# Attention PV accumulation, its evacuation and gating, and the scratch buffers around them

A Trainium2 kernel in Tile, reviewed for correctness before it was run.

## The reference

~~~python
import math
import jax
import jax.numpy as jnp
from jax import lax
import numpy as np
D_MODEL = 1024
BATCH = 1
SEQ = 512
DEPTH = 2
CTX_LEN = 256
GRID_W = 64
HEAD_DIM = 64
MIX_W = D_MODEL
A_HEADS = D_MODEL // (4 * HEAD_DIM)
A_DK = HEAD_DIM // 2
A_DV = HEAD_DIM
A_W = A_HEADS * HEAD_DIM
B_HEADS = 3 * D_MODEL // (8 * HEAD_DIM)
B_KV_HEADS = 2
B_W = B_HEADS * HEAD_DIM
B_KV_W = B_KV_HEADS * HEAD_DIM
C_HEADS = 3 * D_MODEL // (8 * HEAD_DIM)
C_W = C_HEADS * HEAD_DIM
WIN_H = 8
WIN_W = 16
Q_BLOCK = 128
ROPE_THETA = 10000.0
EPS = 1e-6
SPLIT_SIZES = (A_W, A_W, A_W, A_W, B_W, B_KV_W, B_KV_W, B_W, C_W, C_W, C_W, C_W)
IN_W = sum(SPLIT_SIZES)
kernel_name = 'hybrid_diff_gqa_natten_prefix_dit'
def rms_norm(x, g):
    xf = x.astype(jnp.float32)
    y = xf * lax.rsqrt(jnp.mean(xf * xf, axis=-1, keepdims=True) + EPS)
    return (y * g.astype(jnp.float32)).astype(x.dtype)
def axial_rope(x, row, col):
    d = x.shape[-1]
    nf = d // 4
    inv = ROPE_THETA ** (-jnp.arange(nf, dtype=jnp.float32) / nf)
    ang = jnp.concatenate([row[:, None] * inv, col[:, None] * inv], axis=-1)
    shape = (1, x.shape[1]) + (1,) * (x.ndim - 3) + (d // 2,)
    cos = jnp.cos(ang).reshape(shape)
    sin = jnp.sin(ang).reshape(shape)
    xf = x.astype(jnp.float32)
    x1, x2 = xf[..., : d // 2], xf[..., d // 2:]
    return jnp.concatenate([x1 * cos - x2 * sin, x2 * cos + x1 * sin], axis=-1).astype(x.dtype)
def map_query_blocks(fn, q):
    b, s = q.shape[:2]
    nb = s // Q_BLOCK
    qb = jnp.moveaxis(q.reshape((b, nb, Q_BLOCK) + q.shape[2:]), 1, 0)
    out = lax.map(fn, qb)
    return jnp.moveaxis(out, 0, 1).reshape((b, s) + out.shape[3:])
def diff_attend(q, k, v, lam):
    s = jnp.einsum('bqhmd,bkhmd->bhmqk', q, k).astype(jnp.float32) * (q.shape[-1] ** -0.5)
    p = jax.nn.softmax(s, axis=-1)
    a = (p[:, :, 0] - lam * p[:, :, 1]).astype(v.dtype)
    return jnp.einsum('bhqk,bkhd->bqhd', a, v)
def gqa_attend(q, k, v):
    b, nq, h, d = q.shape
    kvh = k.shape[2]
    qg = q.reshape(b, nq, kvh, h // kvh, d)
    s = jnp.einsum('bqhgd,bkhd->bhgqk', qg, k).astype(jnp.float32) * (d ** -0.5)
    p = jax.nn.softmax(s, axis=-1).astype(v.dtype)
    o = jnp.einsum('bhgqk,bkhd->bqhgd', p, v)
    return o.reshape(b, nq, h * v.shape[-1])
def neighbourhood_attend(q, k, v, k_ctx, v_ctx, rpb, rows):
    b, s, h, d = q.shape
    kh = min(WIN_H, rows)
    kw = WIN_W
    scale = d ** -0.5
    qg = q.reshape(b, rows, GRID_W, h, d)
    kg = k.reshape(b, rows, GRID_W, h, d)
    vg = v.reshape(b, rows, GRID_W, h, d)
    r = jnp.arange(rows)
    cidx = jnp.arange(GRID_W)
    r0 = jnp.clip(r - kh // 2, 0, rows - kh)
    key_rows = r0[:, None] + jnp.arange(kh)
    k_blk = kg[:, key_rows]
    v_blk = vg[:, key_rows]
    c0 = jnp.clip(cidx - kw // 2, 0, GRID_W - kw)
    in_win = (cidx[None, :] >= c0[:, None]) & (cidx[None, :] < c0[:, None] + kw)
    dr = key_rows - r[:, None] + (WIN_H - 1)
    dc = jnp.clip(cidx[None, :] - cidx[:, None] + (WIN_W - 1), 0, 2 * WIN_W - 2)
    bias = rpb[:, dr[:, None, :, None], dc[None, :, None, :]]
    s_nb = jnp.einsum('brqhd,brkwhd->bhrqkw', qg, k_blk).astype(jnp.float32) * scale
    s_nb = s_nb + bias.astype(jnp.float32)[None]
    s_nb = jnp.where(in_win[:, None, :], s_nb, -jnp.inf)
    s_cx = jnp.einsum('brqhd,bchd->bhrqc', qg, k_ctx).astype(jnp.float32) * scale
    n_nb = kh * GRID_W
    sc = jnp.concatenate([s_nb.reshape(b, h, rows, GRID_W, n_nb), s_cx], axis=-1)
    p = jax.nn.softmax(sc, axis=-1).astype(v.dtype)
    p_nb = p[..., :n_nb].reshape(b, h, rows, GRID_W, kh, GRID_W)
    p_cx = p[..., n_nb:]
    o = jnp.einsum('bhrqkw,brkwhd->brqhd', p_nb, v_blk) + jnp.einsum('bhrqc,bchd->brqhd', p_cx, v_ctx)
    return o.reshape(b, s, h * d)
def split_proj(p):
    idx = np.cumsum(SPLIT_SIZES)[:-1].tolist()
    return jnp.split(p, idx, axis=-1)
def setup_inputs(seed: int = 0) -> dict:
    key = jax.random.key(seed)
    ks = jax.random.split(key, 22)
    nrm = jax.random.normal
    f32 = jnp.float32
    return {
        'x': nrm(ks[0], (BATCH, SEQ, D_MODEL), f32),
        'c': nrm(ks[1], (BATCH, D_MODEL), f32),
        'ctx': nrm(ks[2], (BATCH, CTX_LEN, D_MODEL), f32),
        'c_ctx': nrm(ks[3], (D_MODEL,), f32),
        'norm_g': 1.0 + 0.05 * nrm(ks[4], (DEPTH, D_MODEL), f32),
        'w_ada': nrm(ks[5], (DEPTH, D_MODEL, 3 * D_MODEL), f32) * (0.5 * D_MODEL ** -0.5),
        'b_ada': 0.01 * nrm(ks[6], (DEPTH, 3 * D_MODEL), f32),
        'w_in': nrm(ks[7], (DEPTH, D_MODEL, IN_W), f32) * (D_MODEL ** -0.5),
        'w_out': nrm(ks[8], (DEPTH, MIX_W, D_MODEL), f32) * (MIX_W ** -0.5),
        'diff_q_norm': 1.0 + 0.05 * nrm(ks[9], (DEPTH, A_DK), f32),
        'diff_k_norm': 1.0 + 0.05 * nrm(ks[10], (DEPTH, A_DK), f32),
        'lambda_q1': 0.1 * nrm(ks[11], (DEPTH, A_DK), f32),
        'lambda_k1': 0.1 * nrm(ks[12], (DEPTH, A_DK), f32),
        'lambda_q2': 0.1 * nrm(ks[13], (DEPTH, A_DK), f32),
        'lambda_k2': 0.1 * nrm(ks[14], (DEPTH, A_DK), f32),
        'diff_subln': 1.0 + 0.05 * nrm(ks[15], (DEPTH, A_DV), f32),
        'gqa_q_norm': 1.0 + 0.05 * nrm(ks[16], (DEPTH, HEAD_DIM), f32),
        'gqa_k_norm': 1.0 + 0.05 * nrm(ks[17], (DEPTH, HEAD_DIM), f32),
        'nat_q_norm': 1.0 + 0.05 * nrm(ks[18], (DEPTH, HEAD_DIM), f32),
        'nat_k_norm': 1.0 + 0.05 * nrm(ks[19], (DEPTH, HEAD_DIM), f32),
        'nat_rpb': 0.1 * nrm(ks[20], (DEPTH, C_HEADS, 2 * WIN_H - 1, 2 * WIN_W - 1), f32),
    }
def reference(x, c, ctx, c_ctx, norm_g, w_ada, b_ada, w_in, w_out, diff_q_norm, diff_k_norm,
              lambda_q1, lambda_k1, lambda_q2, lambda_k2, diff_subln, gqa_q_norm, gqa_k_norm,
              nat_q_norm, nat_k_norm, nat_rpb):
    b, s, _ = x.shape
    n_ctx = ctx.shape[1]
    rows = s // GRID_W
    t = jnp.arange(s)
    row = (t // GRID_W).astype(jnp.float32)
    col = (t % GRID_W).astype(jnp.float32)
    for l in range(DEPTH):
        lam_init = 0.8 - 0.6 * math.exp(-0.3 * l)
        sh, sc, gt = jnp.split(jax.nn.silu(c) @ w_ada[l] + b_ada[l], 3, axis=-1)
        sh_c, sc_c, gt_c = jnp.split(jax.nn.silu(c_ctx) @ w_ada[l] + b_ada[l], 3, axis=-1)
        h = rms_norm(x, norm_g[l]) * (1 + sc[:, None]) + sh[:, None]
        hc = rms_norm(ctx, norm_g[l]) * (1 + sc_c) + sh_c
        qa, ka, va, ga, qb, kb, vb, gb, qn, kn, vn, gn = split_proj(h @ w_in[l])
        qa_c, ka_c, va_c, ga_c, qb_c, kb_c, vb_c, gb_c, qn_c, kn_c, vn_c, gn_c = split_proj(hc @ w_in[l])
        lam = (jnp.exp(jnp.sum(lambda_q1[l] * lambda_k1[l])) - jnp.exp(jnp.sum(lambda_q2[l] * lambda_k2[l]))
               + lam_init).astype(jnp.float32)
        qa = axial_rope(rms_norm(qa.reshape(b, s, A_HEADS, 2, A_DK), diff_q_norm[l]), row, col)
        ka = axial_rope(rms_norm(ka.reshape(b, s, A_HEADS, 2, A_DK), diff_k_norm[l]), row, col)
        ka_c = rms_norm(ka_c.reshape(b, n_ctx, A_HEADS, 2, A_DK), diff_k_norm[l])
        va_c = va_c.reshape(b, n_ctx, A_HEADS, A_DV)
        ka_all = jnp.concatenate([ka, ka_c], axis=1)
        va_all = jnp.concatenate([va.reshape(b, s, A_HEADS, A_DV), va_c], axis=1)
        oa = map_query_blocks(lambda q_blk: diff_attend(q_blk, ka_all, va_all, lam), qa)
        ya = (rms_norm(oa, diff_subln[l]) * (1 - lam_init)).reshape(b, s, A_W) * jax.nn.silu(ga)
        qb = axial_rope(rms_norm(qb.reshape(b, s, B_HEADS, HEAD_DIM), gqa_q_norm[l]), row, col)
        kb = axial_rope(rms_norm(kb.reshape(b, s, B_KV_HEADS, HEAD_DIM), gqa_k_norm[l]), row, col)
        kb_c = rms_norm(kb_c.reshape(b, n_ctx, B_KV_HEADS, HEAD_DIM), gqa_k_norm[l])
        vb_c = vb_c.reshape(b, n_ctx, B_KV_HEADS, HEAD_DIM)
        kb_all = jnp.concatenate([kb, kb_c], axis=1)
        vb_all = jnp.concatenate([vb.reshape(b, s, B_KV_HEADS, HEAD_DIM), vb_c], axis=1)
        yb = map_query_blocks(lambda q_blk: gqa_attend(q_blk, kb_all, vb_all), qb) * jax.nn.silu(gb)
        qn = rms_norm(qn.reshape(b, s, C_HEADS, HEAD_DIM), nat_q_norm[l])
        kn = rms_norm(kn.reshape(b, s, C_HEADS, HEAD_DIM), nat_k_norm[l])
        kn_c = rms_norm(kn_c.reshape(b, n_ctx, C_HEADS, HEAD_DIM), nat_k_norm[l])
        vn_c = vn_c.reshape(b, n_ctx, C_HEADS, HEAD_DIM)
        yn = neighbourhood_attend(qn, kn, vn.reshape(b, s, C_HEADS, HEAD_DIM), kn_c, vn_c, nat_rpb[l], rows)
        yn = yn * jax.nn.silu(gn)
        y = jnp.concatenate([ya, yb, yn], axis=-1) @ w_out[l]
        if l < DEPTH - 1:
            qa_c = rms_norm(qa_c.reshape(b, n_ctx, A_HEADS, 2, A_DK), diff_q_norm[l])
            oa_c = diff_attend(qa_c, ka_c, va_c, lam)
            ya_c = (rms_norm(oa_c, diff_subln[l]) * (1 - lam_init)).reshape(b, n_ctx, A_W) * jax.nn.silu(ga_c)
            qb_c = rms_norm(qb_c.reshape(b, n_ctx, B_HEADS, HEAD_DIM), gqa_q_norm[l])
            yb_c = gqa_attend(qb_c, kb_c, vb_c) * jax.nn.silu(gb_c)
            qn_c = rms_norm(qn_c.reshape(b, n_ctx, C_HEADS, HEAD_DIM), nat_q_norm[l])
            yn_c = gqa_attend(qn_c, kn_c, vn_c) * jax.nn.silu(gn_c)
            ctx = ctx + gt_c * (jnp.concatenate([ya_c, yb_c, yn_c], axis=-1) @ w_out[l])
        x = x + gt[:, None] * y
    return x
_drawn_inputs = setup_inputs
def setup_inputs(seed=0):
    import zlib
    import numpy as np
    out = dict(_drawn_inputs(seed))
    spreads = {}
    factors = {'norm_g': 8.0,
     'b_ada': 8.0,
     'diff_q_norm': 8.0,
     'diff_k_norm': 8.0,
     'lambda_q1': 8.0,
     'lambda_k1': 8.0,
     'lambda_q2': 8.0,
     'lambda_k2': 8.0,
     'diff_subln': 8.0,
     'gqa_q_norm': 8.0,
     'gqa_k_norm': 8.0,
     'nat_q_norm': 8.0,
     'nat_k_norm': 8.0,
     'nat_rpb': 8.0}
    for name, (base, spread) in spreads.items():
        noise = np.random.default_rng([zlib.crc32(name.encode()), seed]).standard_normal(out[name].shape)
        drawn = base * np.exp(spread * noise) if base else spread * noise
        out[name] = jnp.asarray(drawn.astype(out[name].dtype))
    for name, factor in factors.items():
        out[name] = (out[name] * factor).astype(out[name].dtype)
    return out
~~~

## The kernel before

This version passed the check below.

Parts that the change does not touch are left out, as marked.

~~~python
import math
from contextlib import ExitStack
import concourse.bass as bass
import concourse.tile as tile
from concourse import mybir
from concourse.masks import make_identity
from concourse._compat import with_exitstack
F32 = mybir.dt.float32
F32R = mybir.dt.float32r
F16 = mybir.dt.float16
U32 = mybir.dt.uint32
I32 = mybir.dt.int32
AF = mybir.ActivationFunctionType
ALU = mybir.AluOpType
AX = mybir.AxisListType
PSUM = bass.MemoryType.PSUM
DRAM = bass.MemoryType.DRAM
EPS = 1e-6
LN_P = 15.0 * math.log(2.0)
QS = 2.0 ** -14
DEPTH = 2
D = 1024
KT = 8
NL = 512
NT = 768
RAWB = 3
HLB = 6
NSM = 512
BT = 6 * 256 + 6 * 192 + 256
REST = {"C": 7}
AK = [[6, 2, 0, 2], [0, 1, 0, 2]]
VSHARE = {"HA": (0, 1), "H": (0, 1), "G": (1, 1), "T": (1, 4), "HC": (1, 8)}
# ... lines 33 to 39 left out
class WStream:
    def __init__(self, nc, pool, pieces, share):
        self.share = share
        self.nc, self.pool, self.pieces = nc, pool, pieces
# ... lines 44 to 46 left out
    def _load(self):
        i = self.nload
        raw = self.pool.tile([128, 768], F32, tag="raw", bufs=RAWB, name="raw")
# ... lines 50 to 55 left out
    def _split(self):
# ... lines 57 to 59 left out
        if kind == "w":
            kts = self.pieces[i][2]
            hi = self.pool.tile([128, 768], F32R, tag="whi", bufs=HLB, name="whi")[:, : kts * n]
            lo = self.pool.tile([128, 768], F32R, tag="wlo", bufs=HLB, name="wlo")[:, : kts * n]
# ... lines 64 to 88 left out
def tile_hybrid_block(ctx: ExitStack, tc: tile.TileContext, xT_d, cT_d, ng_d, w_ada, bT_d, w_in, w_out,
                      small_d, rope_d, btab_d, out):
    nc = tc.nc
    pool = ctx.enter_context(tc.tile_pool(name="sb", bufs=1))
    psS = ctx.enter_context(tc.tile_pool(name="psS", bufs=2, space=PSUM))
    psP = ctx.enter_context(tc.tile_pool(name="psP", bufs=2, space=PSUM))
    psV = ctx.enter_context(tc.tile_pool(name="psV", bufs=2, space=PSUM))
    dram = ctx.enter_context(tc.tile_pool(name="dr", bufs=1, space=DRAM))
    V, A, G, PE, SP = nc.vector, nc.scalar, nc.gpsimd, nc.tensor, nc.sync
    share = Share(nc)
    def sb(shape, dt=F32, tag="", bufs=1):
        return pool.tile(shape, dt, tag=tag, bufs=bufs, name=tag)
# ... lines 101 to 118 left out
    o_d = [dram.tile([NT, D], F32, name=f"o_d{i}") for i in range(DEPTH)]
    g_d = [dram.tile([NT, D], F32, name=f"g_d{i}") for i in range(DEPTH)]
    part_d = dram.tile([128, KT, NT], F32, name="part_d")
    x1_d = dram.tile([128, KT, NL], F32, name="x1_d")
# ... lines 123 to 138 left out
    SW = (NL, NT - NL)
# ... lines 140 to 145 left out
    def new_mods(l):
        mods[l] = (sb([128, KT, 2], F32, "mA", 2), sb([128, KT, 2], F32, "mB", 2), sb([128, KT, 2], F32, "mG", 2))
    def ada_load(l, bs, spare=False):
        ts = []
        for b in bs:
# ... lines 151 to 160 left out
    def ada_pair(load):
# ... lines 162 to 164 left out
        ps = psV.tile([128, 512], F32, tag="pv", name="ada")
# ... lines 166 to 183 left out
    def ada_blocks(blocks):
        def load(l, b):
            ts = []
            for r in range(2):
                t = sb([128, 512], F32, "adw", 2).rearrange("p (k n) -> p k n", n=128)
                SP.dma_start(out=t, in_=w_ada[l, 512 * r:512 * r + 512, 128 * b:128 * b + 128].rearrange(
                    "(k p) n -> p k n", p=128))
                ts.append(t)
# ... lines 192 to 194 left out
        for i, (l, b) in enumerate(blocks):
# ... lines 196 to 198 left out
            ps = (psV if share.phase == "1" else psP).tile([128, 512], F32, tag="pv" if share.phase == "1" else "p",
                                                           name="ada")
            for r in range(2):
                for g in range(4):
                    PE.matmul(ps[32 * g:32 * g + 32, 0:128], lhsT=cS[:, 4 * r + g, :], rhs=ts[r][:, g, :],
                              start=(r == 0), stop=(r == 1), tile_position=(0, 32 * g))
            if i + 1 < len(blocks):
                nxt = prio(-100)(load)(*blocks[i + 1])
            t = sb([128, 128], F32, "adt", 1)
            V.tensor_copy(t, ps[:, 0:128])
            src = ps[:, 128:130]
            PE.matmul(src, lhsT=t, rhs=sel, start=True, stop=True)
            w, kt = divmod(b, 8)
            if w == 1:
# ... lines 213 to 218 left out
    def ada_step():
        st["done"] = st.get("done", -1) + 1
        next(st["ada"], None)
    CH = {
        "a0": ([(256, 384)], 384), "a1": ([(640, 128), (0, 256)], 384),
        "b0": ([(1408, 256)], 256), "b1": ([(1024, 384)], 384),
        "c0": ([(2432, 384)], 384), "c1": ([(2816, 384)], 384), "c2": ([(2048, 384)], 384),
        "ga": ([(768, 256)], 256), "gb": ([(1664, 384)], 384), "gn": ([(3200, 384)], 384),
    }
    FA = ["b0", "b1", "gb"]
    FB = ["c0", "c1", "c2", "gn"]
    FC = ["y", "o"]
    YE = 2
    F1 = ["a1", "ga"]
    ORDER = [c for c in ["a0"] + F1 + FA + FB + FC if c in CH]
    VCOL = {"a0": (256, 384), "a1": (0, 128), "b0": (128, 256), "c1": (0, 384)}
# ... lines 235 to 243 left out
    OKT = {"ab": [(0, 3), (3, 2)], "n": [(5, 3)]}
    pieces, pidx = [], {}
    for l in range(DEPTH):
        for c in ORDER:
            cols, n = CH[c]
            pidx[l, c] = []
            for q in range(4):
                srcs, off = [], 0
                for c0, w in cols:
                    srcs.append((w_in[l, 256 * q:256 * q + 256, c0:c0 + w].rearrange("(k p) n -> p k n", p=128),
                                 off, w))
                    off += w
                pidx[l, c].append(len(pieces))
                pieces.append(("w", n, 2, srcs) + ((v_norm(l, c, q),) if c in VCOL else ()))
        for part in ("ab", "n"):
            for oc in range(4):
                pidx[l, part, oc] = []
                for k0, nk in OKT[part]:
                    src = w_out[l, 128 * k0:128 * k0 + 128 * nk, 256 * oc:256 * oc + 256].rearrange(
                        "(k p) n -> p k n", p=128)
                    pidx[l, part, oc].append(len(pieces))
                    pieces.append(("w", 256, nk, [(src, 0, 256)]))
    W = WStream(nc, pool, pieces, share)
    lc = {}
    def pow2(dst, src):
        V.tensor_single_scalar(dst.bitcast(U32), src.bitcast(U32), 0x7F800000, op=ALU.bitwise_and)
    def layer_consts(l):
        sm = sb([128, NSM], F32, "tA", 1)
        SP.dma_start(out=sm, in_=small_d[l:l + 1, :].broadcast_to([128, NSM]))
        rp = sb([128, 384], F32, "xn", 5).rearrange("p (j d) -> p j d", d=96)
        SP.dma_start(out=rp, in_=rope_d)
        dq, dk, gq, gk, nq, nk = (sm[:, a:b] for a, b in
                                  ((0, 32), (32, 64), (64, 128), (128, 192), (192, 256), (256, 320)))
        lq1, lk1, lq2, lk2 = (sm[:, 320 + 32 * i:352 + 32 * i] for i in range(4))
        sub = sm[:, 448:512]
        c = {}
        gn = sb([128, 64], F32, "gnk")
        V.tensor_tensor(out=gn, in0=nq, in1=nk, op=ALU.mult)
        mx = sb([128, 8], F32, "gmx")
        for i, g in enumerate((dq, dk, gq, gk, gn)):
            V.tensor_reduce(out=mx[:, i:i + 1], in_=g, axis=AX.X, op=ALU.max, apply_absolute_value=True)
        pw = sb([128, 8], F32, "gpw")
        pow2(pw[:, 0:5], mx[:, 0:5])
        V.tensor_single_scalar(pw[:, 0:5], pw[:, 0:5], 1.0, op=ALU.max)
        ip = sb([128, 8], F32, "gip")
        V.reciprocal(ip[:, 0:5], pw[:, 0:5])
        sc = sb([128, 8], F32, "gsc", 2)
        V.tensor_scalar(out=sc[:, 0:2], in0=pw[:, 0:4:2], scalar1=2.0 ** -26, scalar2=None, op0=ALU.mult)
        V.tensor_tensor(out=sc[:, 0:2], in0=sc[:, 0:2], in1=pw[:, 1:4:2], op=ALU.mult)
        V.tensor_scalar(out=sc[:, 1:2], in0=sc[:, 1:2], scalar1=2.0, scalar2=None, op0=ALU.mult)
        V.tensor_scalar(out=sc[:, 2:3], in0=pw[:, 4:5], scalar1=2.0 ** -25, scalar2=None, op0=ALU.mult)
        V.tensor_scalar(out=sc[:, 3:6], in0=sc[:, 0:3], scalar1=-1.0, scalar2=None, op0=ALU.mult)
        V.reciprocal(sc[:, 6:7], sc[:, 2:3])
        c["sc"] = {"A": sc[:, 0:1], "B": sc[:, 1:2], "C": sc[:, 2:3]}
        c["nsc"] = {"A": sc[:, 3:4], "B": sc[:, 4:5], "C": sc[:, 5:6]}
# ... lines 299 to 308 left out
        for grp, d, off in (("A", 32, 0), ("B", 64, 32)):
            h = d // 2
            cos, sin = rp[:, :, off:off + h], rp[:, :, off + h:off + d]
            for w in "qk":
                g = c["g"][grp + w]
                t1 = sb([128, 4, d], F32, f"t1{grp}{w}")
                t2 = sb([128, 4, d], F32, f"t2{grp}{w}")
                g1 = g[:, 0:h].unsqueeze(1).to_broadcast([128, 4, h])
                g2 = g[:, h:d].unsqueeze(1).to_broadcast([128, 4, h])
                G.tensor_tensor(out=t1[:, :, 0:h], in0=cos, in1=g1, op=ALU.mult)
                G.tensor_tensor(out=t1[:, :, h:d], in0=cos, in1=g2, op=ALU.mult)
# ... lines 320 to 325 left out
        for i, (a, b) in enumerate(((lq1, lk1), (lq2, lk2))):
            V.tensor_tensor(out=lt, in0=a, in1=b, op=ALU.mult)
            V.tensor_reduce(out=lm[:, i:i + 1], in_=lt, axis=AX.X, op=ALU.add)
        A.activation(out=lm[:, 2:4], in_=lm[:, 0:2], func=AF.Exp)
        V.tensor_tensor(out=lm[:, 4:5], in0=lm[:, 3:4], in1=lm[:, 2:3], op=ALU.subtract)
        V.tensor_scalar(out=lm[:, 4:5], in0=lm[:, 4:5], scalar1=-li, scalar2=None, op0=ALU.add)
        c["nlam"] = lm[:, 4:5]
        V.tensor_reduce(out=lm[:, 5:6], in_=lm[:, 4:5], axis=AX.X, op=ALU.max, apply_absolute_value=True)
        V.tensor_scalar(out=lm[:, 5:6], in0=lm[:, 5:6], scalar1=1.0, scalar2=None, op0=ALU.add)
        pow2(lm[:, 5:6], lm[:, 5:6])
# ... lines 336 to 345 left out
    def norm_finish(st_, pst=None):
        acc = nbuf["t"][:, 0:NT]
        rs = nbuf["t"][:, NT:2 * NT]
        js = range(4) if st_ == 0 else range(4, 6)
        n = len(js)
        c0, w = 128 * js[0], 128 * n
        if pst is None:
            ps = psV.tile([128, 512], F32, tag="pv", name="ssq")
            for i, j in enumerate(js):
                PE.matmul(ps[:, i:i + 1], lhsT=acc[:, 128 * j:128 * j + 128], rhs=colD, start=True, stop=True)
        else:
            ps = pst[:, js[0]:js[0] + n]
        r = rsqrt(ps[:, 0:n], n, 1.0, EPS)
        ps = psV.tile([128, 512], F32, tag="pv", name="rsb")
        for i, j in enumerate(js):
            PE.matmul(ps[:, 128 * i:128 * i + 128], lhsT=r[:, i:i + 1].to_broadcast([128, 128]), rhs=ident,
                      start=True, stop=True)
        A.copy(out=rs[:, c0:c0 + w], in_=ps[:, 0:w])
        return rs[:, c0:c0 + w]
    def norm_both():
        acc = nbuf["t"][:, 0:NT]
        rs = nbuf["t"][:, NT:2 * NT]
        ps = psV.tile([128, 512], F32, tag="pv", name="ssq")
# ... lines 369 to 371 left out
        for st_, js in ((0, range(4)), (1, range(4, 6))):
            ps = psP.tile([128, 512], F32, tag="p", name="rsb")
# ... lines 374 to 389 left out
    NH = {"A": 8, "B": 6, "C": 6}
    NV = {"A": 4, "B": 2, "C": 6}
    def open_group(l, g):
# ... lines 393 to 399 left out
        G.memset(s["V"][:, :, :, 0:1], 1.0)
    def bc(ap, shape):
        return ap.to_broadcast(shape)
    batch = {}
# ... lines 404 to 481 left out
    def v_scale(l, c):
        a = vn[l, c]
        V.tensor_reduce(out=a[:, 4:5], in_=a[:, 0:4], axis=AX.X, op=ALU.add)
        ps = (psV if c == "a0" else psP).tile([128, 512], F32, tag="pv" if c == "a0" else "p", name="vb")
# ... lines 486 to 496 left out
    def h_bound(l):
# ... lines 498 to 503 left out
        ps = (psP if l else psV).tile([128, 512], F32, tag="p" if l else "pv", name="hb")
# ... lines 505 to 531 left out
    GCOL = {"ga": (0, 256), "gb": (256, 384), "gn": (640, 384)}
# ... lines 533 to 543 left out
    def y_turn(pool_, o, f0, n, j, spans):
        k0, nk = f0 // 128, n // 128
        ps = pool_.tile([128, 512], F32, tag="p" if pool_ is psP else "pv", name="yt")
# ... lines 547 to 560 left out
    def y_pair(l, j):
        ps = psP.tile([128, 512], F32, tag="p", name="yt")
# ... lines 563 to 603 left out
    def proj_first(l, c, groups, before):
        open_group(l, c[0].upper())
        n = CH[c][1]
        for gi, js in enumerate(groups):
            accs = []
            for x, j in enumerate(js):
                if x > 1 or gi:
                    if x % 2 == 0:
                        t = psS.tile([128, 1024], F32, tag="s", name="projs")
                    accs.append(t[:, 512 * (x % 2):512 * (x % 2) + n])
                else:
                    accs.append(psP.tile([128, 512], F32, tag="p", name="proj")[:, 0:n])
# ... lines 616 to 627 left out
    def proj(l, chunks):
        for c in chunks:
# ... lines 630 to 632 left out
            for j, n in tl:
                last = j == tl[-1][0]
                ps = psP.tile([128, 512], F32, tag="p", name="proj")
# ... lines 636 to 648 left out
    def units(l, g):
# ... lines 650 to 659 left out
        return cs + us if g == "C" else us + cs
    def blocks_of(g, hd):
        if g == "A":
            return hd, 8 + hd, None, None
# ... lines 664 to 669 left out
    def qk_mm(g, ps, hd, q, nq, k, w):
# ... lines 671 to 673 left out
        Q, K = s[qp], s[kp]
# ... lines 675 to 679 left out
    def stage_S(l, u, i=0):
        g, j, segs = u["g"], u["j"], u["segs"]
        if g == "C" and u["lat"]:
            if u["segs"][0] % 2 == 0:
                acc["sc"] = psS.tile([128, 1024], F32, tag="s", name="sc")
            ps = acc["sc"][:, 512 * (u["segs"][0] % 2):512 * (u["segs"][0] % 2) + 512]
        else:
            ps = psS.tile([128, 1024], F32, tag="s", name="sc")
        u["ps", i] = ps
        hd = segs[i]
        if not u["lat"]:
            u["w"] = 256
            for i, hd in enumerate(segs):
                qk_mm(g, ps[:, 256 * i:256 * i + 256], hd, ("C", 128 * (j - 4)), 128, ("C", 0), 256)
        elif g != "C":
            u["w"] = 768
            qk_mm(g, ps[:, 0:512], hd, ("L", 128 * j), 128, ("L", 0), 512)
            qk_mm(g, ps[:, 512:768], hd, ("L", 128 * j), 128, ("C", 0), 256)
        elif j < 3:
            u["w"] = 512
            qk_mm(g, ps[:, 0:256], hd, ("L", 128 * j), 128, ("L", 128 * j), 256)
            qk_mm(g, ps[:, 256:512], hd, ("L", 128 * j), 128, ("C", 0), 256)
        else:
            u["w"] = 384
            qk_mm(g, ps[0:64, 0:128], hd, ("L", 384), 64, ("L", 384), 128)
            qk_mm(g, ps[64:128, 0:128], hd, ("L", 448), 64, ("L", 0), 128)
            qk_mm(g, ps[:, 128:384], hd, ("L", 384), 128, ("C", 0), 256)
    def alone(u):
        return u["g"] == "A" and u["lat"]
    def stage_M(l, u, i=0):
        ps, w, ns = u["ps", i], u["w"], 1 if alone(u) else len(u["segs"])
        mx = sb([128, 4], F32, "mx", 8)
        nb = sb([128, 4], F32, "nb", 8)
        if u["g"] == "C" and u["lat"]:
            bt = st["bt"]
            hd = u["segs"][0]
            z = 6 * 256 + 6 * 192
            if u["j"] < 3:
                o0, h = 256 * hd, 256
            else:
                o0, h = 6 * 256 + 192 * hd, 192
            b2 = bass.AP(tensor=bt.tensor, offset=bt.offset + o0, ap=[list(bt.ap[0]), [z - o0, 2], [1, h]])
            v = ps[:, 0:w].rearrange("p (a b) -> p a b", a=2)
            V.tensor_tensor_reduce(out=v, in0=v, in1=b2, scale=1.0, scalar=-3.0e38, op0=ALU.add, op1=ALU.max,
                                   accum_out=mx[:, 0:1])
        else:
            V.tensor_reduce(out=mx[:, 0:ns], in_=ps[:, 0:w * ns].rearrange("p (a b) -> p a b", b=w), axis=AX.X,
                            op=ALU.max)
        V.tensor_scalar(out=nb[:, 0:ns], in0=mx[:, 0:ns], scalar1=lc[l]["nsc"][u["g"]],
                        scalar2=lc[l]["lnp"] if u["g"] == "A" else LN_P, op0=ALU.mult,
                        op1=ALU.add)
        u["nb", i] = nb
    def stage_E(l, u, i=0):
        w = u["w"]
        p = sb([128, 768], F32, "p32", 3)
        if u["g"] == "A" and u["segs"][i] == 0:
            acc["dn", u["j"]] = sb([128, 2, 8], F32, "dn", 3)
        for x in [0] if alone(u) else range(len(u["segs"])):
            hd = u["segs"][i + x]
            kw = dict(accum_out=acc["dn", u["j"]][:, hd % 2, hd // 2:hd // 2 + 1]) if u["g"] == "A" else {}
            A.activation(out=p[:, w * x:w * x + w], in_=u["ps", i][:, w * x:w * x + w], func=AF.Exp,
                         bias=u["nb", i][:, x:x + 1], scale=lc[l]["sc"][u["g"]], **kw)
        u["p", i] = p
    def stage_H(l, u, lo_eng):
        hl = sb([128, 1536], F16, "hl", 4)
        if u["g"] == "A":
            n, h = u["w"], u["segs"][0] // 2
            den = acc["dn", u["j"]]
            p0 = u["p", 0][:, 0:n]
            p = u["p", 1][:, 0:n] if u["lat"] else u["p", 0][:, n:2 * n]
            k = den[:, 1, 4 + h:5 + h]
            V.reciprocal(k, den[:, 1, h:h + 1])
            V.scalar_tensor_tensor(out=k, in0=den[:, 0, h:h + 1], scalar=lc[l]["nlam"], in1=k, op0=ALU.mult,
                                   op1=ALU.mult)
            V.scalar_tensor_tensor(out=p, in0=p, scalar=k, in1=p0, op0=ALU.mult, op1=ALU.add)
        else:
            n = u["w"] * len(u["segs"])
            p = u["p", 0][:, 0:n]
        A.copy(out=hl[:, 0:n], in_=p)
        lo_eng.tensor_tensor(out=hl[:, n:2 * n], in0=p, in1=hl[:, 0:n], op=ALU.subtract)
        pt = sb([128, 12, 128], F16, "pt", 4)
        SP.dma_start_transpose(out=pt[:, 0:n // 64, :], in_=hl[:, 0:2 * n])
        u["pt"] = pt
    def stage_PV(l, u):
        g, j, segs, w = u["g"], u["j"], u["segs"], u["w"]
        s = st[g]
        pt = u["pt"]
        if g == "A":
            segs = segs[:1]
        nb = w * len(segs) // 128
        for i, hd in enumerate(segs):
            if g == "A":
                sl, vh, width = hd // 2, hd // 2, 4
            else:
                sl, vh, width = hd % 3, (hd // 3 if g == "B" else hd), 3
            if sl == 0:
                acc["pv"] = psV.tile([128, 512], F32, tag="pv", name="pv")
            c0, nc0 = (1, 128) if g == "A" else (0, 129)
            po = acc["pv"][:, (nc0 + 1) // 2 * 2 * sl:][:, 0:nc0]
            V_ = s["V"][:, :, vh, :]
            if not u["lat"]:
                blocks = [(2 * i, 4, None), (2 * i + 1, 5, None)]
            elif g != "C":
                blocks = [(b, b, None) for b in range(6)]
            elif j < 3:
                blocks = [(2, 4, None), (3, 5, None), (0, j, None), (1, j + 1, None)]
            else:
                blocks = [(1, 4, None), (2, 5, None), (0, 3, 0), (0, 0, 64)]
            first = True
            for x, (b, vt, half) in enumerate(blocks):
                last = x == len(blocks) - 1
                r = slice(0, 128) if half is None else slice(half, half + 64)
                stop = last or half == 0
                PE.matmul(po[r, :], lhsT=pt[:, b, r], rhs=V_[:, vt, c0:129], start=first, stop=False)
                PE.matmul(po[r, 0:65 - c0], lhsT=pt[:, nb + b, r], rhs=V_[:, vt, c0:65], start=False, stop=stop)
                first = False
            if (sl == width - 1) if len(segs) == 1 else (i == len(segs) - 1):
                pv_evac(l, u, g, j, hd // width if g != "A" else 0, width, acc["pv"])
    def pv_evac(l, u, g, j, idx, width, ps):
        s = st[g]
        if g == "A":
            tA = sb([128, 512], F32, "tA", 1)
            tv, sq = (tA[:, a:a + 256].rearrange("p (h d) -> p h d", d=64) for a in (0, 256))
            V.tensor_reduce(out=tv, in_=bass.AP(tensor=ps.tensor, offset=ps.offset,
                                                ap=[list(ps.ap[0]), [128, 4], [1, 64], [64, 2]]),
                            axis=AX.X, op=ALU.add)
            o = sb([128, 384], F32, "o", 2)
            ov = o[:, 0:256].rearrange("p (h d) -> p h d", d=64)
            r = acc["dn", j][:, 0, 4:8]
            V.reciprocal(r, acc["dn", j][:, 0, 0:4])
            V.tensor_tensor(out=r, in0=r, in1=s["cA"], op=ALU.mult)
            V.tensor_tensor(out=ov, in0=tv, in1=bc(r.unsqueeze(2), [128, 4, 64]), op=ALU.mult)
            G.tensor_tensor(out=sq, in0=ov, in1=ov, op=ALU.mult)
            ss = sb([128, 4], F32, "ssA", 4)
            V.tensor_reduce(out=ss, in_=sq, axis=AX.X, op=ALU.add)
            ss = rsqrt(ss, 4, 1.0 / 64, EPS, "rsA", 2)
            V.tensor_tensor(out=ov, in0=ov, in1=bc(ss.unsqueeze(2), [128, 4, 64]), op=ALU.mult)
            G.tensor_tensor(out=ov, in0=ov, in1=bc(lc[l]["sub"].unsqueeze(1), [128, 4, 64]), op=ALU.mult)
            share("G").tensor_tensor(out=o[:, 0:256], in0=o[:, 0:256], in1=acc["g", j], op=ALU.mult)
            SP.dma_start(out=o_d[l][128 * j:128 * j + 128, 0:256], in_=o[:, 0:256])
            return
        v = ps[:, 0:130 * width].rearrange("p (h c) -> p h c", c=130)
        den = v[:, :, 0:1]
        two = bass.AP(tensor=ps.tensor, offset=ps.offset + 1,
                      ap=[list(ps.ap[0]), [130, width], [1, 64], [64, 2]])
        if idx == 0:
            acc["o"] = sb([128, 384], F32, "o", 2)
        o = acc["o"]
        ov = o[:, 192 * idx:192 * idx + 192].rearrange("p (h d) -> p h d", d=64)
        V.tensor_reduce(out=ov, in_=two, axis=AX.X, op=ALU.add)
        r = sb([128, 4], F32, "rB", 6)
        V.reciprocal(r[:, 0:3], den.rearrange("p h c -> p (h c)"))
        V.tensor_scalar(out=r[:, 0:3], in0=r[:, 0:3], scalar1=s["si2"], scalar2=None, op0=ALU.mult)
        V.tensor_tensor(out=ov, in0=ov, in1=bc(r[:, 0:3].unsqueeze(2), [128, 3, 64]), op=ALU.mult)
        if idx == 1:
            share("G").tensor_tensor(out=o, in0=o, in1=acc["g", j], op=ALU.mult)
            if g == "B" and st.get("y") != l:
                SP.dma_start(out=o_d[l][128 * j:128 * j + 128, 256:640], in_=o)
                return
            if g == "B":
                y_turn(psV, o, 256, 384, j, [(0, 128, 128 * (j % 4))])
                turned.add((l, g, j))
                return
            if j > 3:
                spans = [(0, 128, 128 * (j - 4))]
            elif j < 3:
                spans = [(0, 128, 128 * j + 64)]
            else:
                spans = [(0, 64, 448), (64, 64, 0)]
            y_turn(psV, o, 640, 384, j, spans)
            turned.add((l, g, j))
    turned = set()
    def gate_load(l, g, j):
        f0, n = GCOL["ga" if g == "A" else "gb" if g == "B" else "gn"]
        t = sb([128, 384], F32, "gt", 2)[:, 0:n]
        if g == "C" and j == 3:
            SP.dma_start(out=t[0:64], in_=g_d[l][448:512, 640:1024])
            SP.dma_start(out=t[64:128], in_=g_d[l][0:64, 640:1024])
        else:
            r0 = 128 * j + (64 if g == "C" and j < 3 else 0)
            SP.dma_start(out=t, in_=g_d[l][r0:r0 + 128, f0:f0 + n])
        acc["g", j] = t
    def attn(l, g):
        us = units(l, g)
        n = len(us)
        if g == "A":
            cA = sb([128, 4], F32, "cA", 1)
            for h in range(4):
                V.tensor_copy(cA[:, h:h + 1], st[g]["si", h])
            st[g]["cA"] = cA
        if g == "C":
            bt = sb([128, BT], F32, "stB")
            SP.dma_start(out=bt, in_=btab_d[l])
            for a_, b_ in ((0, 768), (768, 1536), (1536, 2688)):
                A.activation(out=bt[:, a_:b_], in_=bt[:, a_:b_], func=AF.Copy, scale=lc[l]["isc"])
            st["bt"] = bt
        LAG, HLAG = 4, 1
        late = []
        for x in range(n + LAG):
            if x >= LAG:
                k = x - LAG + 1
                if k == n or us[k]["j"] != us[x - LAG]["j"]:
                    while late and late[0] == us[x - LAG]["j"] and any(t not in gates for t in gate_tiles(l, g, late[0])):
                        st["pump"]()
            if x < n:
                if us[x]["segs"][0] == 0:
                    late.append(us[x]["j"])
                pair = g == "C" and us[x]["lat"]
                if alone(us[x]):
                    for i in range(2):
                        for f_ in (stage_S, stage_M, stage_E):
                            f_(l, us[x], i)
                elif not pair:
                    stage_S(l, us[x])
                    stage_M(l, us[x])
                    stage_E(l, us[x])
                elif x % 2 == 0:
                    for f_ in (stage_S, stage_M, stage_E):
                        f_(l, us[x])
                        f_(l, us[x + 1])
            while late and all(t in gates for t in gate_tiles(l, g, late[0])):
                gate_load(l, g, late.pop(0))
            if HLAG <= x < n + HLAG:
                stage_H(l, us[x - HLAG], share("H"))
            if x >= LAG:
                stage_PV(l, us[x - LAG])
# ... lines 906 to 909 left out
    def n_quanta(l, chunks):
        return sum(4 * len(tiles_of(l, c)) if c in CH else (6 if l == 0 else 4) * 2 if c == "y" else
                   8 if c == "n" else 8 * (4 if l == 0 else 2) for c in chunks)
    def fill(l, toks):
        for c in toks:
            if c in CH:
                yield from proj(l, [c])
            elif c == "y":
                n = 6 if l == 0 else 4
                for j in range(0, n, 2):
# ... lines 920 to 922 left out
                for j in range(n):
                    if (l, "B", j) not in turned:
                        y_build(l, "gb", j)
                    yield
            elif c == "n":
                for db in range(KT):
                    while any((l, "C", j) not in turned for j in range(3)):
                        yield
                    out_head(l, db)
# ... lines 932 to 934 left out
    def both(l, g, chunks, lead=0):
        share.phase = g
        f = fill(l, chunks)
        nf = n_quanta(l, chunks)
        na = len(units(l, g)) + 4
        for _ in range(lead):
            next(f, None)
# ... lines 942 to 946 left out
        for x, _ in enumerate(attn(l, g)):
            want = min(nf, lead + (nf - lead - REST.get(g, 0)) * (x + 1) // (na - (YE if g == "B" else 0)))
            while done[0] < want:
                next(f, None)
                done[0] += 1
            if g == "B" and done[0] >= nf and st.get("y") != l:
                run(f)
                open_y(l)
                st["y"] = l
        run(f)
    def out_mm(ps, l, part, oc, b, st_, done):
        w = SW[st_]
        kts = [(i, k0 + k, k) for i, (k0, nk) in zip(pidx[l, part, oc], OKT[part]) for k in range(nk)]
        for x, (i, kt, k) in enumerate(kts):
            hi, lo = W.hl[i]
            yh, yl = yT["h"][st_][:, kt, :], yT["l"][st_][:, kt, :]
            wh, wl = (t[:, k, 128 * b:128 * b + 128] for t in (hi, lo))
            PE.matmul(ps[:, 0:w], lhsT=wh, rhs=yh, start=(x == 0), stop=False)
            PE.matmul(ps[:, 0:w], lhsT=wh, rhs=yl, start=False, stop=False)
            PE.matmul(ps[:, 0:w], lhsT=wl, rhs=yh, start=False, stop=(x == len(kts) - 1))
            if done and (x == len(kts) - 1 or kts[x + 1][0] != i):
                W.done(i)
    def out_parts(l):
        if l + 1 == DEPTH:
            for h in range(2):
                st["part", h] = big(1, F32, [128, KT // 2, NL])
                for q in range(2):
                    SP.dma_start(out=st["part", h][:, 2 * q:2 * q + 2, :], in_=x1_d[:, 4 * h + 2 * q:4 * h + 2 * q + 2, :])
        for oc in range(4):
            if oc == 1 and l + 1 < DEPTH:
                layer_consts(l + 1)
                h_bound(l + 1)
            for st_ in range(2 if l == 0 else 1):
                _, t0, w = streams[st_]
                for b in range(2):
# ... lines 982 to 984 left out
                    else:
                        xo = sb([128, 576], F32, "stg", 2) if st_ == 0 else sb([128, 384], F32, "tb", 2)
                        xo = xo[:, 0:w]
                        SP.dma_start(out=xo, in_=xT_d[:, db, t0:t0 + w])
                    ps = psP.tile([128, 512], F32, tag="p", name="op")
                    out_mm(ps, l, "ab", oc, b, st_, b == 1 and (st_ == 1 or l))
                    V.scalar_tensor_tensor(out=xo, in0=ps[:, 0:w], scalar=mods[l][2][:, db, st_:st_ + 1], in1=xo,
                                           op0=ALU.mult, op1=ALU.add)
                    if l + 1 < DEPTH:
                        SP.dma_start(out=part_d[:, db, t0:t0 + w], in_=xo)
                    yield
                    yield
    def out_final(l, db, st_, dst_t):
        _, t0, w = streams[st_]
        xo = sb([128, 768], F32, *(("hl", 4) if db % 2 else ("pt", 4)))[:, 0:w]
        SP.dma_start(out=xo, in_=part_d[:, db, t0:t0 + w])
        ps = psP.tile([128, 512], F32, tag="p", name="op")
        out_mm(ps, l, "n", db // 2, db % 2, st_, db % 2 == 1 and st_ == 0)
        dst = dst_t[:, db, :]
        V.scalar_tensor_tensor(out=dst, in0=ps[:, 0:w], scalar=mods[l][2][:, db, st_:st_ + 1], in1=xo,
                               op0=ALU.mult, op1=ALU.add)
        if st_ == 0:
            SP.dma_start(out=x1_d[:, db, :], in_=dst)
        norm_acc(dst, db, st_)
    def out_n(ps, l, db, cols, done):
        kts = [(i, k0 + k, k) for i, (k0, nk) in zip(pidx[l, "n", db // 2], OKT["n"]) for k in range(nk)]
        for x, (i, kt, k) in enumerate(kts):
            yh, yl = (cols(yT[a][0][:, kt, :]) for a in "hl")
            wh, wl = (t[:, k, 128 * (db % 2):128 * (db % 2) + 128] for t in W.hl[i])
            PE.matmul(ps, lhsT=wh, rhs=yh, start=(x == 0), stop=False)
            PE.matmul(ps, lhsT=wh, rhs=yl, start=False, stop=False)
            PE.matmul(ps, lhsT=wl, rhs=yh, start=False, stop=(x == len(kts) - 1))
        if done:
            W.done(i)
    def out_head(l, db):
        ps = psP.tile([128, 512], F32, tag="p", name="oh")[:, 0:384]
        out_n(ps, l, db, lambda t: t[:, 64:448], False)
        dst = st["part", db // 4][:, db % 4, 64:448]
        V.scalar_tensor_tensor(out=dst, in0=ps, scalar=mods[l][2][:, db, 0:1], in1=dst, op0=ALU.mult, op1=ALU.add)
        SP.dma_start(out=out[:, db, 128:512], in_=dst)
    def out_tail(l):
        for h in range(2):
            ps = psP.tile([128, 512], F32, tag="p", name="ot")
            p = st["part", h]
            t = sb([128, 4, 128], F32, "tA", 1)
            v = [ps[:, 128 * d:128 * d + 128].rearrange("p (a t) -> p a t", a=2) for d in range(4)]
            for d in range(4):
                out_n(v[d], l, 4 * h + d, ends, d % 2 == 1)
            for d in range(4):
                V.scalar_tensor_tensor(out=t[:, d, :].rearrange("p (a t) -> p a t", a=2), in0=v[d], scalar=mods[l][2][:, 4 * h + d, 0:1],
                                       in1=ends(p[:, d, :]), op0=ALU.mult, op1=ALU.add)
            SP.dma_start(out=out[:, 4 * h:4 * h + 4, 0:128], in_=t)
    def ends(t):
        return bass.AP(tensor=t.tensor, offset=t.offset, ap=[list(x) for x in t.ap[:-1]] + [[448, 2], [1, 64]])
    def norm_acc(src, db, st_, spare=False):
        _, t0, w = streams[st_]
        acc = nbuf["t"][:, t0:t0 + w]
        if db == 0:
            A.activation(out=acc, in_=src, func=AF.Square)
            return
        if spare and st_:
            sq = sb([128, 384], F32, "xn", 5)[:, 0:w]
        else:
            sq = sb([128, 768], F32, "p32", 3)[:, 0:w]
        A.activation(out=sq, in_=src, func=AF.Square)
        V.tensor_tensor(out=acc, in0=acc, in1=sq, op=ALU.add)
    make_identity(nc, ident)
    G.memset(ones, 1.0)
    G.memset(colD, 1.0 / D)
    G.memset(cS, 0.0)
    if True:
        cT = sb([128, KT, 2], F32, "cT")
        SP.dma_start(out=cT, in_=cT_d)
        x = [big(0), big(1)]
        for h in range(4):
            for st_, t0, w in streams:
                SP.dma_start(out=x[st_][:, 2 * h:2 * h + 2, :], in_=xT_d[:, 2 * h:2 * h + 2, t0:t0 + w])
        warm = psS.tile([128, 1024], F32, tag="s", name="warm")
        for h, n in ((1, 2), (2, 1), (3, 1)):
            for _ in range(n):
                PE.matmul(warm[:, 0:512], lhsT=ident, rhs=x[0][:, 2 * h, :], start=True, stop=True)
        SP.dma_start(out=ng, in_=ng_d)
        SP.dma_start(out=bT, in_=bT_d)
        V.tensor_tensor(out=sel, in0=ident[:, 0:2], in1=ident[:, 32:34], op=ALU.add)
        V.tensor_tensor(out=sel, in0=sel, in1=ident[:, 64:66], op=ALU.add)
# ... lines 1070 to 1081 left out
        for kt in range(1, KT):
            ada0.append(ada_load(0, (8 + kt, kt), kt % 3 == 2))
            if kt % 2 == 1 and kt < 7:
                W.advance(kt // 2 + 2)
        ada_pair(ada0[0])
# ... lines 1087 to 1096 left out
        st["ada"] = ada_blocks([(0, b) for b in range(16, 24)] + [(1, b) for kt in range(KT) for b in (8 + kt, kt)]
                               + [(1, b) for b in range(16, 24)])
        share.phase = "1"
        proj_first(0, "a0", [[0, 1, 2, 3, 4, 5]], before0)
        for _ in range(AK[0][0] + 1):
            ada_step()
        for l in range(DEPTH):
            share.phase = "1"
            st["cad"] = AK[l][1]
            run(fill(l, F1))
# ... lines 1107 to 1135 left out
_INS = ["xT", "cT", "ng", "w_ada", "bT", "w_in", "w_out", "small", "rope", "btab"]
# ... lines 1137 to 1183 left out
def kernel(**inputs):
# ... lines 1185 to 1192 left out
    for name in _INS:
        a = _np.ascontiguousarray(data[name])
        arrays[f"in_{name}_dram"] = a
        args.append(nc.dram_tensor(f"in_{name}_dram", a.shape, _mybir.dt.from_np(a.dtype), kind="ExternalInput").ap())
    args.append(nc.dram_tensor("out_0_dram", (128, KT, NL), F32, kind="ExternalOutput").ap())
# ... lines 1198 to 1205 left out
~~~

## The change

The product of the probabilities with the low half of V is now accumulated in PSUM onto the same columns as the high half. A head then needs 64 or 65 columns instead of 128 or 129, and the reduction that summed the halves disappears. All six heads of a B or C tile fit in one PSUM bank, so each tile is evacuated once. The gate is multiplied by the softmax reciprocal on GpSimd, and one Vector multiply then reads PSUM and writes the gated output. The single-slot `tA` scratch is replaced by the `stg` and `sq` tags.

~~~diff
--- before.py
+++ after.py
@@ -267,9 +267,9 @@
     lc = {}
     def pow2(dst, src):
         V.tensor_single_scalar(dst.bitcast(U32), src.bitcast(U32), 0x7F800000, op=ALU.bitwise_and)
     def layer_consts(l):
-        sm = sb([128, NSM], F32, "tA", 1)
+        sm = sb([128, 576], F32, "stg", 2)[:, 0:NSM]
         SP.dma_start(out=sm, in_=small_d[l:l + 1, :].broadcast_to([128, NSM]))
         rp = sb([128, 384], F32, "xn", 5).rearrange("p (j d) -> p j d", d=96)
         SP.dma_start(out=rp, in_=rope_d)
         dq, dk, gq, gk, nq, nk = (sm[:, a:b] for a, b in
@@ -767,16 +767,14 @@
         if g == "A":
             segs = segs[:1]
         nb = w * len(segs) // 128
         for i, hd in enumerate(segs):
-            if g == "A":
-                sl, vh, width = hd // 2, hd // 2, 4
-            else:
-                sl, vh, width = hd % 3, (hd // 3 if g == "B" else hd), 3
+            sl, vh = (hd // 2, hd // 2) if g == "A" else (hd, hd // 3 if g == "B" else hd)
             if sl == 0:
                 acc["pv"] = psV.tile([128, 512], F32, tag="pv", name="pv")
-            c0, nc0 = (1, 128) if g == "A" else (0, 129)
-            po = acc["pv"][:, (nc0 + 1) // 2 * 2 * sl:][:, 0:nc0]
+            c0, step = (1, 64) if g == "A" else (0, 66)
+            po = acc["pv"][:, step * sl:step * sl + 65 - c0]
+            pv = po[:, 1 - c0:65 - c0]
             V_ = s["V"][:, :, vh, :]
             if not u["lat"]:
                 blocks = [(2 * i, 4, None), (2 * i + 1, 5, None)]
             elif g != "C":
@@ -789,21 +787,19 @@
             for x, (b, vt, half) in enumerate(blocks):
                 last = x == len(blocks) - 1
                 r = slice(0, 128) if half is None else slice(half, half + 64)
                 stop = last or half == 0
-                PE.matmul(po[r, :], lhsT=pt[:, b, r], rhs=V_[:, vt, c0:129], start=first, stop=False)
-                PE.matmul(po[r, 0:65 - c0], lhsT=pt[:, nb + b, r], rhs=V_[:, vt, c0:65], start=False, stop=stop)
+                PE.matmul(po[r, :], lhsT=pt[:, b, r], rhs=V_[:, vt, c0:65], start=first, stop=False)
+                PE.matmul(pv[r, :], lhsT=pt[:, b, r], rhs=V_[:, vt, 65:129], start=False, stop=False)
+                PE.matmul(po[r, :], lhsT=pt[:, nb + b, r], rhs=V_[:, vt, c0:65], start=False, stop=stop)
                 first = False
-            if (sl == width - 1) if len(segs) == 1 else (i == len(segs) - 1):
-                pv_evac(l, u, g, j, hd // width if g != "A" else 0, width, acc["pv"])
-    def pv_evac(l, u, g, j, idx, width, ps):
+            if (segs[0] == 3 and i == 2) if len(segs) == 3 else sl == (3 if g == "A" else 5):
+                pv_evac(l, u, g, j, acc["pv"])
+    def pv_evac(l, u, g, j, ps):
         s = st[g]
         if g == "A":
-            tA = sb([128, 512], F32, "tA", 1)
-            tv, sq = (tA[:, a:a + 256].rearrange("p (h d) -> p h d", d=64) for a in (0, 256))
-            V.tensor_reduce(out=tv, in_=bass.AP(tensor=ps.tensor, offset=ps.offset,
-                                                ap=[list(ps.ap[0]), [128, 4], [1, 64], [64, 2]]),
-                            axis=AX.X, op=ALU.add)
+            tv = ps[:, 0:256].rearrange("p (h d) -> p h d", d=64)
+            sq = sb([128, 384], F32, "sq", 2)[:, 0:256].rearrange("p (h d) -> p h d", d=64)
             o = sb([128, 384], F32, "o", 2)
             ov = o[:, 0:256].rearrange("p (h d) -> p h d", d=64)
             r = acc["dn", j][:, 0, 4:8]
             V.reciprocal(r, acc["dn", j][:, 0, 0:4])
@@ -817,38 +813,31 @@
             G.tensor_tensor(out=ov, in0=ov, in1=bc(lc[l]["sub"].unsqueeze(1), [128, 4, 64]), op=ALU.mult)
             share("G").tensor_tensor(out=o[:, 0:256], in0=o[:, 0:256], in1=acc["g", j], op=ALU.mult)
             SP.dma_start(out=o_d[l][128 * j:128 * j + 128, 0:256], in_=o[:, 0:256])
             return
-        v = ps[:, 0:130 * width].rearrange("p (h c) -> p h c", c=130)
-        den = v[:, :, 0:1]
-        two = bass.AP(tensor=ps.tensor, offset=ps.offset + 1,
-                      ap=[list(ps.ap[0]), [130, width], [1, 64], [64, 2]])
-        if idx == 0:
-            acc["o"] = sb([128, 384], F32, "o", 2)
-        o = acc["o"]
-        ov = o[:, 192 * idx:192 * idx + 192].rearrange("p (h d) -> p h d", d=64)
-        V.tensor_reduce(out=ov, in_=two, axis=AX.X, op=ALU.add)
-        r = sb([128, 4], F32, "rB", 6)
-        V.reciprocal(r[:, 0:3], den.rearrange("p h c -> p (h c)"))
-        V.tensor_scalar(out=r[:, 0:3], in0=r[:, 0:3], scalar1=s["si2"], scalar2=None, op0=ALU.mult)
-        V.tensor_tensor(out=ov, in0=ov, in1=bc(r[:, 0:3].unsqueeze(2), [128, 3, 64]), op=ALU.mult)
-        if idx == 1:
-            share("G").tensor_tensor(out=o, in0=o, in1=acc["g", j], op=ALU.mult)
-            if g == "B" and st.get("y") != l:
-                SP.dma_start(out=o_d[l][128 * j:128 * j + 128, 256:640], in_=o)
-                return
-            if g == "B":
-                y_turn(psV, o, 256, 384, j, [(0, 128, 128 * (j % 4))])
-                turned.add((l, g, j))
-                return
-            if j > 3:
-                spans = [(0, 128, 128 * (j - 4))]
-            elif j < 3:
-                spans = [(0, 128, 128 * j + 64)]
-            else:
-                spans = [(0, 64, 448), (64, 64, 0)]
-            y_turn(psV, o, 640, 384, j, spans)
+        v = ps[:, 0:396].rearrange("p (h c) -> p h c", c=66)
+        o = sb([128, 384], F32, "o", 2)
+        r = sb([128, 8], F32, "rB", 4)[:, 0:6]
+        V.reciprocal(r, v[:, :, 0:1].rearrange("p h c -> p (h c)"))
+        V.tensor_scalar(out=r, in0=r, scalar1=s["si2"], scalar2=None, op0=ALU.mult)
+        gt = acc["g", j].rearrange("p (h d) -> p h d", d=64)
+        G.tensor_tensor(out=gt, in0=gt, in1=bc(r.unsqueeze(2), [128, 6, 64]), op=ALU.mult)
+        V.tensor_tensor(out=o.rearrange("p (h d) -> p h d", d=64), in0=v[:, :, 1:65], in1=gt, op=ALU.mult)
+        if g == "B" and st.get("y") != l:
+            SP.dma_start(out=o_d[l][128 * j:128 * j + 128, 256:640], in_=o)
+            return
+        if g == "B":
+            y_turn(psV, o, 256, 384, j, [(0, 128, 128 * (j % 4))])
             turned.add((l, g, j))
+            return
+        if j > 3:
+            spans = [(0, 128, 128 * (j - 4))]
+        elif j < 3:
+            spans = [(0, 128, 128 * j + 64)]
+        else:
+            spans = [(0, 64, 448), (64, 64, 0)]
+        y_turn(psV, o, 640, 384, j, spans)
+        turned.add((l, g, j))
     turned = set()
     def gate_load(l, g, j):
         f0, n = GCOL["ga" if g == "A" else "gb" if g == "B" else "gn"]
         t = sb([128, 384], F32, "gt", 2)[:, 0:n]
@@ -1025,9 +1014,9 @@
     def out_tail(l):
         for h in range(2):
             ps = psP.tile([128, 512], F32, tag="p", name="ot")
             p = st["part", h]
-            t = sb([128, 4, 128], F32, "tA", 1)
+            t = sb([128, 576], F32, "stg", 2)[:, 0:512].rearrange("p (d t) -> p d t", t=128)
             v = [ps[:, 128 * d:128 * d + 128].rearrange("p (a t) -> p a t", a=2) for d in range(4)]
             for d in range(4):
                 out_n(v[d], l, 4 * h + d, ends, d % 2 == 1)
             for d in range(4):
~~~

## The check

The check is the build for the chip, then a run in the instruction-level simulator with its race detector on. The run must end, and the outputs must be finite and agree with the reference within bounds. The ways it can end:

A. it passes
B. a data race: two accesses to the same memory (SBUF, PSUM or DRAM) that nothing orders, a PSUM bank conflict among them
C. a semaphore race: a wait that different increments can meet, or an increment or clear that is not ordered with a wait and can change what the wait sees
D. deadlock or hang: instructions wait on each other for ever, whether the build finds the cycle, the simulator stops, or the run times out
E. NaN or inf turns up in an output or on the way
F. wrong values: finite, but they differ from the reference by more than the check allows
G. a read of memory that was never written or still holds another tile's data, or an access out of bounds
H. the build refuses the kernel: no space, an operand or instruction that the hardware rules do not allow, or a check of the builder such as low-precision accumulation
I. the chip stops the program with an error

## The review, before the run

**Columns and bank size.** For A, `c0, step = (1, 64)` gives `po` 64 columns per head, and four heads end at column 256. For B and C, `step` is 66 and `po` is 65 wide. The last head covers 330..394, inside the 512 fp32 columns of a bank. `pv = po[:, 1 - c0:65 - c0]` is `po[:, 0:64]` for A and `po[:, 1:65]` for B and C. That keeps the ones-column sum in column 0 untouched by V-low. The rhs widths match: `c0:65` is 64 or 65 columns and `65:129` is 64.

**Written-bits.** The Trainium skill page on PSUM says a starting matmul clears the bits of its whole bank in the quadrants it writes, but leaves the data. Each head's blocks run to the end before the next head's `start=first`, so no open sum loses its bits. Within a head, the first matmul sets the bits of every `po` column, and the `pv` and low-P matmuls add to those. For C with `j == 3`, the two full-height blocks come first, then the 64-row halves. Every row is therefore started, and `stop` now covers all of `po`.

**When evacuation fires.** A truncates `segs` to one entry and fires at `sl == 3`, that is `hd == 6`. Latent B and C have one head per unit and fire at `sl == 5`. Context units hold three heads, because `p32` and `hl` are sized for 3 × 256 columns. They fire for `segs[0] == 3 and i == 2`. The tile is allocated only at `hd == 0`. The old single `acc["o"]` already required heads 0–2 and 3–5 of one `j` to be adjacent.

**PSUM slots.** `pv` has two slots. One tile now lives for six heads, and `y_turn(psV, ...)` takes the other after the last matmul. The Vector read of `v` releases the first slot without waiting on anything later. No cycle appears.

**Evacuation reads.** `v` covers 396 columns with pitch 66. Column 65 of each pitch is never written, and only `0:1` and `1:65` are read. The Vector multiply has one PSUM input (`v`) and one SBUF input (`gt`). GpSimd sees only `gt` and `r`, both in SBUF.

**Gate in place.** `gt` is `acc["g", j]`, written by `gate_load`. It is now overwritten by GpSimd and read by Vector. It is used once per group and `j`, at the last head, the same point as before. The loop that pumps until `gate_tiles` are in `gates` still runs before that unit's `stage_PV`. Tile orders DMA, GpSimd and Vector on the tile.

**Scratch tags.** `sm` moves to `stg`, which has two slots of 576 columns, enough for 512. In `out_parts`, the neighbouring `stg` users are `xo` tiles, whose last reader is a DMA issued earlier in the code. `lc[l]["sub"]` must already be a copy: the old evacuation reallocated `tA` with one slot before reading it. `out_tail` takes 512 of 576 columns twice, which is safe. `rB` goes from 6 slots to 4, its tile from 16 bytes a partition to 32.

**Least trusted place.** `sb([128, 384], F32, "sq", 2)` deserves the least trust. Other users of that tag are not visible. If it is a new tag, it adds 3072 bytes per partition against 2048 freed from `tA`. If it is shared, interleaved projection work could hold its slots. The 384-wide shape, cut to 256, suggests an existing tag, and `sq` here is consumed at once by `V.tensor_reduce`. Likewise, a `stg` user held across `layer_consts(0)` cannot be fully excluded.

**Numerics.** The old reduction added the two halves with equal weight, so accumulating them in PSUM is the same sum with slightly different fp32 rounding. Multiplying gate by reciprocal first only reassociates three factors. The result is no larger than before, and any underflow affects negligible outputs.

**Alignment.** `pv` may start at an odd fp32 column. That is 4-byte aligned, and the kernel already writes matmuls to `ps[:, i:i + 1]`. Odd fp16 rhs starts were already used too.

Chances: A 88%, B 1%, C 0.5%, D 3%, E 0.5%, F 3%, G 1%, H 2.5%, I 0.5%.

Forecast: A.

## The result

The version passed the check. It also gave the right result on a Trainium2 chip.

## An earlier try

An earlier version of this change read memory that it had not written, or went out of bounds:

~~~text
RuntimeError: Attempt to read data for psum tensor pv_5579 (id: 176) accessed memory that's potentially conflicting with
  - pv_4680 (line 773, id: 148)
~~~

From that version to this one:

~~~diff
--- before.py
+++ after.py
@@ -786,19 +786,19 @@
             first = True
             for x, (b, vt, half) in enumerate(blocks):
                 last = x == len(blocks) - 1
                 r = slice(0, 128) if half is None else slice(half, half + 64)
                 stop = last or half == 0
                 PE.matmul(po[r, :], lhsT=pt[:, b, r], rhs=V_[:, vt, c0:65], start=first, stop=False)
                 PE.matmul(pv[r, :], lhsT=pt[:, b, r], rhs=V_[:, vt, 65:129], start=False, stop=False)
                 PE.matmul(po[r, :], lhsT=pt[:, nb + b, r], rhs=V_[:, vt, c0:65], start=False, stop=stop)
                 first = False
-            if sl == (3 if g == "A" else 5) or (len(segs) == 3 and segs[0] == 3 and i == 2):
+            if (segs[0] == 3 and i == 2) if len(segs) == 3 else sl == (3 if g == "A" else 5):
                 pv_evac(l, u, g, j, acc["pv"])
     def pv_evac(l, u, g, j, ps):
         s = st[g]
         if g == "A":
             tv = ps[:, 0:256].rearrange("p (h d) -> p h d", d=64)
             sq = sb([128, 384], F32, "sq", 2)[:, 0:256].rearrange("p (h d) -> p h d", d=64)
             o = sb([128, 384], F32, "o", 2)
             ov = o[:, 0:256].rearrange("p (h d) -> p h d", d=64)
             r = acc["dn", j][:, 0, 4:8]
@@ -816,34 +816,33 @@
             return
         v = ps[:, 0:396].rearrange("p (h c) -> p h c", c=66)
         o = sb([128, 384], F32, "o", 2)
         r = sb([128, 8], F32, "rB", 4)[:, 0:6]
         V.reciprocal(r, v[:, :, 0:1].rearrange("p h c -> p (h c)"))
         V.tensor_scalar(out=r, in0=r, scalar1=s["si2"], scalar2=None, op0=ALU.mult)
         gt = acc["g", j].rearrange("p (h d) -> p h d", d=64)
         G.tensor_tensor(out=gt, in0=gt, in1=bc(r.unsqueeze(2), [128, 6, 64]), op=ALU.mult)
         V.tensor_tensor(out=o.rearrange("p (h d) -> p h d", d=64), in0=v[:, :, 1:65], in1=gt, op=ALU.mult)
-        if True:
-            if g == "B" and st.get("y") != l:
-                SP.dma_start(out=o_d[l][128 * j:128 * j + 128, 256:640], in_=o)
-                return
-            if g == "B":
-                y_turn(psV, o, 256, 384, j, [(0, 128, 128 * (j % 4))])
-                turned.add((l, g, j))
-                return
-            if j > 3:
-                spans = [(0, 128, 128 * (j - 4))]
-            elif j < 3:
-                spans = [(0, 128, 128 * j + 64)]
-            else:
-                spans = [(0, 64, 448), (64, 64, 0)]
-            y_turn(psV, o, 640, 384, j, spans)
+        if g == "B" and st.get("y") != l:
+            SP.dma_start(out=o_d[l][128 * j:128 * j + 128, 256:640], in_=o)
+            return
+        if g == "B":
+            y_turn(psV, o, 256, 384, j, [(0, 128, 128 * (j % 4))])
             turned.add((l, g, j))
+            return
+        if j > 3:
+            spans = [(0, 128, 128 * (j - 4))]
+        elif j < 3:
+            spans = [(0, 128, 128 * j + 64)]
+        else:
+            spans = [(0, 64, 448), (64, 64, 0)]
+        y_turn(psV, o, 640, 384, j, spans)
+        turned.add((l, g, j))
     turned = set()
     def gate_load(l, g, j):
         f0, n = GCOL["ga" if g == "A" else "gb" if g == "B" else "gn"]
         t = sb([128, 384], F32, "gt", 2)[:, 0:n]
         if g == "C" and j == 3:
             SP.dma_start(out=t[0:64], in_=g_d[l][448:512, 640:1024])
             SP.dma_start(out=t[64:128], in_=g_d[l][0:64, 640:1024])
         else:
             r0 = 128 * j + (64 if g == "C" and j < 3 else 0)
~~~

## Which parts matter

Each of these was run through the same check:

- the change without its part at lines 271 to 271 (from `sm = sb([128, NSM], F32, "tA", 1)`) of the kernel before: passed the check
- the change without its part at lines 793 to 805 (from `PE.matmul(po[r, :], lhsT=pt[:, b, r], rhs=V_[:, vt, c0:129], start=fir`) of the kernel before: was refused by the build ("AssertionError: matmul output free dimension mismatch: expected 128 (rhs free dimension), but got 64 /   line 1099, in tile_hybrid_block: both(l, "A", FA) /   line 938, in both: for x, _ in enumerate(attn(l, g)):")

## Why

**When the bank is evacuated.** Two versions differ only here, apart from a removed `if True:` that changes nothing. The earlier try fired on `sl == (3 if g == "A" else 5) or (...)` and was refused for reading bytes of an older `pv` tile. The final version fires a three-head unit only on `segs[0] == 3 and i == 2`.

The two conditions can differ only in a unit of three heads that holds head 5, when it does not both open with head 3 and end with head 5. The old code shows which order that implies:
- `sl = hd % 3` with allocation at `sl == 0` put head 3 first.
- One 192-column block per `hd // width` kept heads 3, 4 and 5 together.

So some B or C context unit runs 3, 5, 4. `units` is left out, so this is deduced.

In that order the earlier condition is true at `i == 1`. Head 4 owns columns 264..328, and its matmuls are not yet issued. `v = ps[:, 0:396]` spans them, and the reciprocal of `v[:, :, 0:1]` already reads column 264. Those bytes belonged to an earlier tile in the slot, which fits the message. At `i == 2` all three heads are complete, in whatever order they came. Latent B and C units carry one head each and fire at head 5, with heads 0..4 already done.

**Sums in one bank.** Each head opens with one full-height `start=first` matmul, then adds V-low and P-low. By the PSUM page of the Trainium skill, a starting matmul clears the bits of its whole bank in the quadrants it writes, but not the data. A finished head therefore survives the next head's start. Two heads accumulated in alternation would lose partial sums (not run). For C with `j == 3`, the blocks at heights 0 and 64 come after two full-height ones, so both halves of the rows have been started.

**The denominator column.** `pv = po[:, 1 - c0:65 - c0]` is columns 1..64 of a B or C head and columns 0..63 of an A head. Column 0 of a B or C head thus holds only the sums over the ones column. A view starting at column 0 for B and C would have added V-low to the denominator and put every V-low term one column off (not run).

**Widths.** Restoring old lines 793 to 805 alone (the matmuls, the firing condition, the `pv_evac` signature and the A half-sum) was refused: "expected 128 (rhs free dimension), but got 64". The narrow `po` and the narrow rhs belong together. Four A heads end at 256 and six B or C heads end at 395, both within 512.

**Evacuation.** The Vector multiply takes `v` from PSUM and `gt` from SBUF, so it has one PSUM input. The GpSimd multiply takes `gt` and `r`, both in SBUF. Tile orders the gate load, the in-place GpSimd multiply and the Vector read on one tile. The multiply runs once per tile because the firing condition holds once. The earlier condition would have fired again at `i == 2` and scaled the gate twice, had the run got that far.

**Scratch.** The version with `sm` left on `tA` also passed, so moving it to `stg` is not needed to pass the check.

**Not settled.** The use of the `sq` tag, the smaller `rB` count and the `out_tail` move were not tried apart. The margin of the value comparison is not shown.

## On a chip

This version also gave the right result on a Trainium2 chip, as the result states. A simulator pass alone would leave open whether the chip's has_written bits, which the PSUM page measures per quadrant and column, treat heads packed into one bank the same way. The chip run answers that for the inputs used, and nothing shown covers others.

## The review in hindsight

The forecast was right. It rested on three steps: column spans inside one bank, each head finishing before the next start, and evacuation at the last head.

The step on firing was correct but thin. It recorded "They fire for `segs[0] == 3 and i == 2`" without asking why the condition is not simply `sl == 5`. That is the only working difference from the failed try. The old `sl = hd % 3`, together with firing at `i == len(segs) - 1`, already hinted that heads in a unit need not ascend.

The numerics clause "any underflow affects negligible outputs" was asserted without a bound on `si2`, whose definition is left out. The runs agree with the conclusion for the inputs used, but they do not prove that clause.

The doubt about the `sq` tag was reasonable, and the pass closed it.

## What to carry to other kernels

When several results are packed into one PSUM tile, trigger the evacuation on the last one issued, not on the highest index, and check the order in which the loop visits them. An early trigger reads columns whose sums are not yet written; here they still belonged to the slot's previous tile. When results share a bank and a quadrant, check that their columns are disjoint, that each sum finishes before the next starting matmul in its quadrants, and that no other engine accesses the bank in those quadrants while TensorE writes it there: that start clears the bank's written-bits in its quadrants but not its data. When an output slice is narrowed, check that every matmul into it has an rhs of the same width.
